# A change to a kernel

A Trainium2 kernel in Tile. Each change is traced through the code before it is run; then its result is given, and at the end why.

## The reference

~~~python
import jax, jax.numpy as jnp
from jax import lax
import numpy as np
D_MODEL = 1024
BATCH = 1
SEQ = 1024
DEPTH = 1
GRID_W = 64
HEAD_DIM = 64
D_MIX = D_MODEL
A_HEADS = 8
A_KV_HEADS = 2
B_HEADS = 8
A_WIDTH = A_HEADS * HEAD_DIM
A_KV_WIDTH = A_KV_HEADS * HEAD_DIM
B_WIDTH = B_HEADS * HEAD_DIM
SPLITS = (A_WIDTH, A_KV_WIDTH, A_KV_WIDTH, A_WIDTH, B_WIDTH, B_WIDTH, B_WIDTH, B_WIDTH)
D_IN = sum(SPLITS)
Q_BLOCK = 128
AXIS_DIM = HEAD_DIM // 2
ROPE_PAIRS = AXIS_DIM // 2
ROPE_THETA = 10000.0
NA_KH = 8
NA_KW = 16
NA_COL_BLOCK = 16
NA_BAND = NA_COL_BLOCK + NA_KW
EPS = 1e-6
kernel_name = "hymba_gqa_axialrope_natten_encoder"
def _rmsnorm(x, gain):
    x32 = x.astype(jnp.float32)
    y = x32 * lax.rsqrt(jnp.mean(x32 * x32, axis=-1, keepdims=True) + EPS)
    return (y * gain.astype(jnp.float32)).astype(x.dtype)
def _axial_rope_tables(seq, dtype):
    t = jnp.arange(seq, dtype=jnp.int32)
    row = (t // GRID_W).astype(jnp.float32)
    col = (t % GRID_W).astype(jnp.float32)
    inv = ROPE_THETA ** (-jnp.arange(ROPE_PAIRS, dtype=jnp.float32) * (2.0 / AXIS_DIM))
    ang_r = row[:, None] * inv[None, :]
    ang_c = col[:, None] * inv[None, :]
    ang = jnp.concatenate([ang_r, ang_r, ang_c, ang_c], axis=-1)
    return jnp.cos(ang)[:, None, :].astype(dtype), jnp.sin(ang)[:, None, :].astype(dtype)
def _rotate_half_axial(x):
    shp = x.shape
    xr = x.reshape(shp[:-1] + (2, 2, ROPE_PAIRS))
    x1 = xr[..., 0, :]
    x2 = xr[..., 1, :]
    return jnp.stack([-x2, x1], axis=-2).reshape(shp)
def _gqa_blocked(q, k, v):
    b, s, h, d = q.shape
    hk = k.shape[2]
    g = h // hk
    nb = s // Q_BLOCK
    qb = q.reshape(b, nb, Q_BLOCK, hk, g, d).transpose(1, 0, 2, 3, 4, 5)
    scale = d ** -0.5
    def block(qi):
        sc = jnp.einsum('bqkgd,bskd->bkgqs', qi, k).astype(jnp.float32) * scale
        p = jax.nn.softmax(sc, axis=-1).astype(v.dtype)
        return jnp.einsum('bkgqs,bskd->bqkgd', p, v)
    o = lax.map(block, qb)
    return o.transpose(1, 0, 2, 3, 4, 5).reshape(b, s, h * d)
def _neighbourhood_attn(q, k, v, rpb):
    b, s, h, d = q.shape
    rows = s // GRID_W
    kh = min(NA_KH, rows)
    n_cb = GRID_W // NA_COL_BLOCK
    qg = q.reshape(b, rows, GRID_W, h, d)
    kg = k.reshape(b, rows, GRID_W, h, d)
    vg = v.reshape(b, rows, GRID_W, h, d)
    c = np.arange(GRID_W)
    col_start = np.clip(c - NA_KW // 2, 0, GRID_W - NA_KW)
    band_start = np.clip(np.arange(n_cb) * NA_COL_BLOCK - NA_KW // 2, 0, GRID_W - NA_BAND)
    band_cols = band_start[:, None] + np.arange(NA_BAND)[None, :]
    qc = c.reshape(n_cb, NA_COL_BLOCK)
    qcs = col_start.reshape(n_cb, NA_COL_BLOCK)
    kc = band_cols[:, None, :]
    col_valid = (kc >= qcs[..., None]) & (kc < qcs[..., None] + NA_KW)
    col_idx = np.clip(kc - qc[..., None] + (NA_KW - 1), 0, 2 * NA_KW - 2)
    rpb_col = rpb[:, :, col_idx]
    mask = jnp.asarray(col_valid[:, :, None, :])
    scale = d ** -0.5
    def row_block(args):
        r, q_row = args
        r0 = jnp.clip(r - kh // 2, 0, rows - kh)
        k_rows = lax.dynamic_slice_in_dim(kg, r0, kh, axis=1)
        v_rows = lax.dynamic_slice_in_dim(vg, r0, kh, axis=1)
        k_band = jnp.take(k_rows, band_cols, axis=2)
        v_band = jnp.take(v_rows, band_cols, axis=2)
        qb = q_row.reshape(b, n_cb, NA_COL_BLOCK, h, d)
        sc = jnp.einsum('bjqhd,bkjchd->bhjqkc', qb, k_band).astype(jnp.float32) * scale
        row_idx = r0 + jnp.arange(kh) - r + (NA_KH - 1)
        bias = rpb_col[:, row_idx].transpose(0, 2, 3, 1, 4)
        sc = jnp.where(mask, sc + bias.astype(jnp.float32), -jnp.inf)
        p = jax.nn.softmax(sc, axis=(-2, -1)).astype(v.dtype)
        o = jnp.einsum('bhjqkc,bkjchd->bjqhd', p, v_band)
        return o.reshape(b, GRID_W, h * d)
    o = lax.map(row_block, (jnp.arange(rows), qg.transpose(1, 0, 2, 3, 4)))
    return o.transpose(1, 0, 2, 3).reshape(b, s, h * d)
def setup_inputs(seed: int = 0) -> dict:
    key = jax.random.key(seed)
    ks = jax.random.split(key, 9)
    x = jax.random.normal(ks[0], (BATCH, SEQ, D_MODEL), jnp.float32)
    norm_gain = 1.0 + 0.02 * jax.random.normal(ks[1], (DEPTH, D_MODEL), jnp.float32)
    w_in = jax.random.normal(ks[2], (DEPTH, D_MODEL, D_IN), jnp.float32) * D_MODEL ** -0.5
    q_norm_a = 1.0 + 0.02 * jax.random.normal(ks[3], (DEPTH, HEAD_DIM), jnp.float32)
    k_norm_a = 1.0 + 0.02 * jax.random.normal(ks[4], (DEPTH, HEAD_DIM), jnp.float32)
    na_rpb = 0.02 * jax.random.normal(ks[5], (DEPTH, B_HEADS, 2 * NA_KH - 1, 2 * NA_KW - 1), jnp.float32)
    w_out = jax.random.normal(ks[6], (DEPTH, D_MIX, D_MODEL), jnp.float32) * D_MIX ** -0.5
    final_norm_gain = 1.0 + 0.02 * jax.random.normal(ks[7], (D_MODEL,), jnp.float32)
    return {"x": x, "norm_gain": norm_gain, "w_in": w_in, "q_norm_a": q_norm_a,
            "k_norm_a": k_norm_a, "na_rpb": na_rpb, "w_out": w_out,
            "final_norm_gain": final_norm_gain}
def reference(x, norm_gain, w_in, q_norm_a, k_norm_a, na_rpb, w_out, final_norm_gain):
    b, s, _ = x.shape
    cos, sin = _axial_rope_tables(s, x.dtype)
    split_at = [int(v) for v in np.cumsum(SPLITS)[:-1]]
    for l in range(DEPTH):
        h = _rmsnorm(x, norm_gain[l])
        proj = h @ w_in[l]
        q_a, k_a, v_a, g_a, q_b, k_b, v_b, g_b = jnp.split(proj, split_at, axis=-1)
        q_a = _rmsnorm(q_a.reshape(b, s, A_HEADS, HEAD_DIM), q_norm_a[l])
        k_a = _rmsnorm(k_a.reshape(b, s, A_KV_HEADS, HEAD_DIM), k_norm_a[l])
        q_a = q_a * cos + _rotate_half_axial(q_a) * sin
        k_a = k_a * cos + _rotate_half_axial(k_a) * sin
        v_a = v_a.reshape(b, s, A_KV_HEADS, HEAD_DIM)
        o_a = _gqa_blocked(q_a, k_a, v_a) * jax.nn.silu(g_a)
        o_b = _neighbourhood_attn(q_b.reshape(b, s, B_HEADS, HEAD_DIM),
                                  k_b.reshape(b, s, B_HEADS, HEAD_DIM),
                                  v_b.reshape(b, s, B_HEADS, HEAD_DIM), na_rpb[l])
        o_b = o_b * jax.nn.silu(g_b)
        mixed = jnp.concatenate([o_a, o_b], axis=-1)
        x = x + mixed @ w_out[l]
    return _rmsnorm(x, final_norm_gain)
_drawn_inputs = setup_inputs
def setup_inputs(seed=0):
    import zlib
    import numpy as np
    out = dict(_drawn_inputs(seed))
    spreads = {}
    factors = {'norm_gain': 8.0,
     'q_norm_a': 8.0,
     'k_norm_a': 8.0,
     'na_rpb': 34.614,
     'final_norm_gain': 8.194}
    for name, (base, spread) in spreads.items():
        noise = np.random.default_rng([zlib.crc32(name.encode()), seed]).standard_normal(out[name].shape)
        drawn = base * np.exp(spread * noise) if base else spread * noise
        out[name] = __import__('jax').numpy.asarray(drawn.astype(out[name].dtype))
    for name, factor in factors.items():
        out[name] = (out[name] * factor).astype(out[name].dtype)
    return out
~~~

## The kernel

This version passes the check below.

~~~python
from contextlib import ExitStack
import numpy as np
import concourse.bass as bass
import concourse.tile as tile
from concourse import mybir
from concourse._compat import with_exitstack
F32 = mybir.dt.float32
F16 = mybir.dt.float16
BF16 = mybir.dt.bfloat16
AF = mybir.ActivationFunctionType
OP = mybir.AluOpType
AX = mybir.AxisListType
PSUM = bass.MemoryType.PSUM
P = 128
KC = 8
NU = 8
GC = 256
NH = 8
D = 64
NX = 4
SKEW_A, SKEW_B = 4, 5
FILL_A = [(4, 4.2), (7, 3.4)]
FILL_A_END = 3
FILL_B = [(12, 3.4), (24, 3), (2, 2.5)]
FILL_B_END = 3
SPLIT_AT = (26, 27, 29, 31, 39, 55, 56)
PREP = {2: 4, 3: 0, 4: 2, 12: 0, 13: 0}
NEG = -1.0e38
EPS = 1e-6
LN_P = 14.0 * float(np.log(2.0))
AREA = 34816
SLOTS = {"both": (16384, 2048, 4), "qc": (24576, 2048, 2), "stg1": (28672, 2048, 3), "stg": (16384, 2048, 4),
         "t": (0, 1536, 5), "ptb": (7680, 1536, 5), "ob": (15360, 1024, 1), "th": (22528, 10240, 2), "y": (22528, 2048, 1),
         "p32": (AREA + 14336, 1536, 2)}
BIAS = {(0, 0): ("ar", 16384), (0, 1): ("rq", 8192), (1, 0): 0, (1, 1): 1}
KVA, QA, QB, KB, VB, GA, GB = 0, 1, 3, 5, 7, 11, 9
ROW0 = [min(max(r - 4, 0), 8) for r in range(16)]
class Flow:
    def __init__(self):
        self.slot = 0
        self.due = {}
        self.queue = []
        self.credit = 0.0
    def at(self, delay, pos, fn, *a):
        self.due.setdefault((self.slot + delay, pos), []).append((fn, a))
    def run(self, pos):
        for fn, a in self.due.pop((self.slot, pos), []):
            fn(*a)
    def add(self, *gens):
        self.queue += gens
    def fill(self, n):
        self.credit += n
        while self.credit >= 1.0 and self.queue:
            try:
                next(self.queue[0])
                self.credit -= 1.0
            except StopIteration:
                self.queue.pop(0)
        if not self.queue:
            self.credit = 0.0
    def step(self, n, first=None, second=None, last=None):
        self.run("pre")
        if first:
            first()
        self.run("mid")
        if second:
            second()
        self.run("post")
        self.fill(n)
        if last:
            last()
        self.run("end")
        self.slot += 1
@with_exitstack
def kernel_body(ctx: ExitStack, tc: tile.TileContext, x: bass.AP, w: bass.AP, wo: bass.AP,
                              gain_in: bass.AP, gain_out: bass.AP, qk_gain: bass.AP, rpb: bass.AP,
                              rope: bass.AP, colmask: bass.AP, headmask: bass.AP, out: bass.AP):
    nc = tc.nc
    act, dve, pool, pe, sp = nc.scalar, nc.vector, nc.gpsimd, nc.tensor, nc.sync
    one = ctx.enter_context(tc.tile_pool(name="one", bufs=1))
    wraw = ctx.enter_context(tc.tile_pool(name="wraw", bufs=2))
    whl = ctx.enter_context(tc.tile_pool(name="whl", bufs=2))
    tiny = ctx.enter_context(tc.tile_pool(name="tiny", bufs=8))
    ps_s = ctx.enter_context(tc.tile_pool(name="ps_s", bufs=2, space=PSUM))
    ps_v = ctx.enter_context(tc.tile_pool(name="ps_v", bufs=2, space=PSUM))
    ps_p = ctx.enter_context(tc.tile_pool(name="ps_p", bufs=2, space=PSUM))
    ctx.enter_context(tc.manual_schedule(engines={pe.engine}))
    fl = Flow()
    at = fl.at
    def dap(t, off, ap):
        return bass.AP(tensor=t.tensor, offset=t.offset + off, ap=ap)
    def rows_of(t, u, width, off, n):
        return dap(t, 8 * u * width + off, [[64 * width, 16], [width, 8], [1, n]])
    ar = one.tile([P, 17, 512], F32, name="ar").rearrange("p a b -> p (a b)")
    rq = one.tile([P, 9, 512], F32, name="rq").rearrange("p a b -> p (a b)")
    def carve(store, off, shape, dt):
        n = 4 if dt == F32 else 2
        t = store[:, off // 4:off // 4 + int(np.prod(shape)) * n // 4]
        t = t if n == 4 else t.bitcast(dt)
        if len(shape) == 1:
            return t
        names = "abcdef"[:len(shape)]
        return t.rearrange(f"p ({' '.join(names)}) -> p {' '.join(names)}", **dict(zip(names, shape)))
    def area(off, shape, dt):
        return carve(ar, off, shape, dt)
    turn = {}
    def slot(kind, shape, dt):
        off, size, n = SLOTS[kind]
        k = turn[kind] = turn.get(kind, -1) + 1
        off += k % n * size
        return area(off, shape[1:], dt) if off < AREA else carve(rq, off - AREA, shape[1:], dt)
    def w4(i, shape, dt, name):
        if i >= 4:
            return area((i - 4) * 4096, shape[1:], dt)
        return one.tile(shape, dt, tag=f"w{i}", name=name)
    def r6(i, shape, dt, name):
        if i >= 2:
            return carve(rq, (i - 2) * 6144, shape[1:], dt)
        return one.tile(shape, dt, tag=f"r{i}", name=name)
    def tn(name, n=1, tag="t"):
        return tiny.tile([P, n], F32, tag=tag, name=name)
    raw, wp, late, x2 = {}, {}, {}, {}
    def load_w(g):
        raw[g] = wraw.tile([P, KC, GC], F32, tag="raw", name=f"raw{g}")
        if g in gate:
            pool.tensor_copy(raw[g][:, 0, :1], xr[gate[g]][:, 1:])
        pool.dma_start(raw[g], w[g] if g < 13 else wo[g - 13])
    xts, gate = [], {}
    ones = area(0, [P], F32)[:1]
    grow = one.tile([P, 1024], F32, tag="gain", name="gain_i")[:1]
    gain = ps_s.tile([P, 1024], F32, tag="s", name="gain_p")
    dve.memset(ones, 1.0)
    mh = one.tile([P, NU], F32, name="mh")
    pool.memset(mh, -0.5)
    qkg = one.tile([P, 4, D], F32, name="qkg")
    def load_x(u):
        xts.append(w4(u % NX, [P, 1024], F32, f"x{u}"))
        (act if u == 0 else sp).dma_start(xts[u], rows_of(x, u, 1024, 0, 1024))
    sp.dma_start(grow, dap(gain_in, 0, [[1024, 1], [1, 1024]]))
    load_x(0)
    for c in range(2):
        cs = slice(c * 512, (c + 1) * 512)
        pe.matmul(gain[:, cs], ones, grow[:, cs], start=True, stop=True)
    raw[0] = wraw.tile([P, KC, GC], F32, tag="raw", name="raw0")
    for i in range(2):
        sp.dma_start(raw[0][:, 4 * i:4 * i + 4], w[0, :, 4 * i:4 * i + 4])
    load_x(1)
    raw[1] = wraw.tile([P, KC, GC], F32, tag="raw", name="raw1")
    def load_w1(*cs):
        for i in cs:
            sp.dma_start(raw[1][:, 2 * i:2 * i + 2], w[1, :, 2 * i:2 * i + 2])
    load_w1(*range(2))
    sm = one.tile([P, 96], F32, name="sm")
    S_, RC, EC = 0, 17, 34
    GX, GXI, GQ, GK, SCA = 51, 52, 53, 54, 55
    SCB, NSB, FB, VF = 56, 58, 60, 62
    G2 = 70
    NSA, SHA = 80, 81
    def col(i, n=1):
        return sm[:, i:i + n]
    def scale_gain():
        dve.tensor_reduce(out=col(GXI), in_=gain, axis=AX.X, op=OP.max, apply_absolute_value=True)
        dve.tensor_scalar(col(GXI), col(GXI), 1e-30, 2.0 ** -10, op0=OP.max, op1=OP.mult)
        dve.reciprocal(col(GX), col(GXI))
    tabs = one.tile([P, 4, NU, D], F32, tag="klo", name="tabs")
    def tables_in():
        sp.dma_start(qkg, dap(qk_gain, 0, [[0, P], [D, 4], [1, D]]))
        for k in range(2):
            sp.dma_start(tabs[:, k], rope[k])
    def tables():
        for k, dst in ((0, GQ), (2, GK)):
            dve.tensor_reduce(out=col(dst), in_=qkg[:, k, :], axis=AX.X, op=OP.max, apply_absolute_value=True)
            dve.tensor_scalar(col(dst), col(dst), 1e-30, 2.0 ** -12, op0=OP.max, op1=OP.mult)
        dve.tensor_tensor(col(SCA), col(GQ), col(GK), op=OP.mult)
        dve.tensor_scalar(col(SCA), col(SCA), 0.125, None, op0=OP.mult)
        dve.tensor_scalar(col(NSA), col(SCA), -1.0, None, op0=OP.mult)
        dve.tensor_scalar(col(SHA), col(SCA), 1e-30, -1.0 / LN_P, op0=OP.max, op1=OP.mult)
        dve.reciprocal(col(SHA), col(SHA))
        for dst in (GQ, GK):
            dve.reciprocal(col(dst), col(dst))
        for k in range(4):
            dve.tensor_scalar(qkg[:, k, :], qkg[:, k, :], col(GQ if k < 2 else GK), None, op0=OP.mult)
    def scale_tab(k):
        pool.tensor_tensor(tabs[:, k], tabs[:, k % 2], qkg[:, k:k + 1, :].to_broadcast([P, NU, D]), op=OP.mult)
    hT = [one.tile([P, KC, 1024], F16, tag=f"hT{i}", name=f"hT{i}") for i in range(2)]
    xhl, xr = {}, {}
    def x_sq(u, e):
        xhl[u] = one.tile([P, 2, 1024], F16, tag=f"m{u % 4}", name=f"xhl{u}")
        xr[u] = tn(f"xs{u}", 2, "xs")
        junk = xhl[u][:, 0].bitcast(BF16)
        if e is act:
            act.activation(junk, xts[u], AF.Square, accum_out=xr[u][:, :1])
        else:
            dve.tensor_tensor_reduce(out=junk, in0=xts[u], in1=xts[u], scale=1.0, scalar=0.0, op0=OP.mult,
                                     op1=OP.add, accum_out=xr[u][:, :1])
    def x_rs(u):
        t = xr[u]
        dve.tensor_scalar(t[:, :1], t[:, :1], 1.0 / 1024, EPS, op0=OP.mult, op1=OP.add)
        pool.tensor_tensor(t[:, 1:], t[:, :1], mh[:, :1], op=OP.pow)
        pool.tensor_tensor(t[:, 1:], t[:, 1:], col(GX), op=OP.mult)
    def x_y(u):
        dve.scalar_tensor_tensor(xts[u], xts[u], xr[u][:, 1:], gain, op0=OP.mult, op1=OP.mult)
        act.activation(xhl[u][:, 0], xts[u], AF.Copy)
        x_t(u, 0)
    def x_lo(u, e):
        e.tensor_tensor(xhl[u][:, 1], xts[u], xhl[u][:, 0], op=OP.subtract)
        x_t(u, 1)
    def x_t(u, i):
        sp.dma_start_transpose(hT[i][:, :, u * P:(u + 1) * P], xhl[u][:, i])
    ahead = []
    def proj_tile(name):
        return ahead.pop(0) if ahead else ps_p.tile([P, 2, GC], F32, tag="pj", name=name)
    wss = {}
    def prep_a(g):
        if g < 15:
            t = whl.tile([P, 2, KC, GC], F16, tag="whl", name=f"whl{g}")
        else:
            if g == 15:
                late["w"] = one.tile([P, 2, 2, KC, GC], F16, tag="hT0", name="whl15")
            t = late["w"][:, g - 15]
        wp[g] = (t[:, 0], t[:, 1])
        wss[g] = tn(f"wss{g}", 1, "ws")
        if g:
            act.activation(wp[g][0].bitcast(BF16), raw[g], AF.Square, accum_out=wss[g])
            return
        late["half"] = tn("wssh", 1, "ws")
        act.activation(wp[g][0][:, :4].bitcast(BF16), raw[g][:, :4], AF.Square, accum_out=late["half"])
    def prep_a2(g):
        dve.tensor_tensor_reduce(out=wp[g][0][:, 4:].bitcast(BF16), in0=raw[g][:, 4:], in1=raw[g][:, 4:], scale=1.0,
                                 scalar=late["half"], op0=OP.mult, op1=OP.add, accum_out=wss[g])
    def prep_b(g):
        pt = ahead.append(proj_tile(f"wt{g}")) or ahead[-1]
        top = [a.bitcast(BF16)[:, 1:2] for a in (mh[:, :1], wss[g])]
        pe.matmul(pt[:, 0, :1], top[0].to_broadcast([P, P]), top[1], start=True, stop=True)
        dve.tensor_scalar(wss[g], pt[:, 0, :1], -2.0 ** -27, 1e-30, op0=OP.mult, op1=OP.add)
        pool.tensor_tensor(col(S_ + g), wss[g], mh[:, :1], op=OP.pow)
    def prep_c(g):
        for i in range(0, KC, KC // 2):
            s = slice(i, i + KC // 2)
            act.activation(wp[g][0][:, s], raw[g][:, s], AF.Copy, scale=col(S_ + g))
    def prep_d(g):
        ready.add(g)
        n = KC if g == 0 else KC // 2
        for i in range(0, KC, n):
            s = slice(i, i + n)
            dve.scalar_tensor_tensor(wp[g][1][:, s], raw[g][:, s], col(S_ + g), wp[g][0][:, s], op0=OP.mult, op1=OP.subtract)
        if g > 1:
            prep_e(g)
        if g > 14:
            t = wraw.tile([P, 2, 1024], F32, tag="raw", name=f"x2{g}")
            for i in range(2):
                x2[2 * g - 26 + i] = t[:, i]
                load_x2(2 * g - 26 + i)
    ready = set()
    def prep_e(g):
        dve.reciprocal(col(RC + g), col(S_ + g))
        if g < 13:
            dve.tensor_scalar(col(RC + g), col(RC + g), col(GXI), None, op0=OP.mult)
        if g in (KVA, QA, QA + 1):
            t = col(EC + g)
            dve.reciprocal(t, col(RC + g))
            dve.tensor_tensor(t, t, t, op=OP.mult)
            dve.tensor_scalar(t, t, EPS, None, op0=OP.mult)
        if g >= GB and g < 13:
            dve.tensor_scalar(col(G2 + g - GB), col(RC + g), 0.5, None, op0=OP.mult)
        if g == KB + 1:
            fin_scales()
        if g == GB + 1:
            vfac()
    pend = []
    def prep(g):
        d = PREP.get(g, 1)
        at(d + 1, "pre", prep_a, g)
        at(d + 2, "mid", pend.append, g)
    def sums_now():
        while pend:
            g = pend.pop(0)
            prep_b(g)
            at(1, "pre", prep_c, g)
            at(1, "post", prep_d, g)
            if g + 2 < 17:
                at(2, "pre", load_w, g + 2)
    def fin_scales():
        for hh in range(2):
            t = col(SCB + hh)
            dve.tensor_tensor(t, col(RC + QB + hh), col(RC + KB + hh), op=OP.mult)
            dve.tensor_scalar(t, t, 2.0 ** 28 / 8, None, op0=OP.mult)
            dve.tensor_scalar(col(NSB + hh), t, -1.0, None, op0=OP.mult)
        dve.reciprocal(col(FB, 2), col(SCB, 2))
    def vfac():
        for hh in range(2):
            t = tn(f"vf{hh}", 1, "ws")
            dve.tensor_tensor(t, col(RC + VB + hh), col(G2 + hh), op=OP.mult)
            dve.tensor_scalar(col(VF + 4 * hh, 4), t.to_broadcast([P, 4]), 2.0 ** 14, None, op0=OP.mult)
    def chunks(ops, n, then=None):
        for i in range(0, len(ops), n):
            for o in ops[i:i + n]:
                pe.matmul(*o[0], **o[1])
            if i + n >= len(ops):
                (then or sums_now)()
            elif 2 * i + 2 * n == len(ops) == 24 and n == 3:
                sums_now()
            yield
    def proj_pair(g, up, lhs, evac):
        pt = proj_tile(f"pj{g}_{up}")
        assert g in ready
        hi, lo = wp[g]
        trips = ((0, hi), (0, lo), (1, hi))
        if (g, up) in ((KVA, 0), (QA, 0)):
            seq = [(k, a, b) for a, b in ((0, hi), (1, hi), (0, lo)) for k in range(KC)]
        else:
            seq = [(k, a, b) for k in range(KC) for a, b in trips]
        for i in range(2):
            ops = [((pt[:, i], lhs(a, k, 2 * up + i), b[:, k]), dict(start=n == 0, stop=n == 23))
                   for n, (k, a, b) in enumerate(seq)]
            yield from chunks(ops, 6, (lambda: evac(pt)) if i else None)
    def from_h(a, k, u):
        return hT[a][:, k, u * P:(u + 1) * P]
    kTa = r6(0, [P, NU, 3, P], F16, "kTa")
    va = r6(1, [P, NU, 2, 2, D], F16, "va")
    qTa = [carve(rq, 8192 * i, [NU, 4, P], F16) for i in range(2)]
    klo1 = carve(rq, 16384, [NU, P], F16)
    def norm_rope(g, up, src, nh, kq, done):
        n = 2 * nh
        s3 = src.rearrange("p a (h d) -> p a h d", d=D)
        if g == KVA:
            both = slot("both", [P, 2, 2, nh, D], F32)
        else:
            both = w4((0, 1, 8, 9)[up] if g == QA + 1 else 4 + up, [P, 2, 2, nh, D], F32, f"qn{g}_{up}")
        qn, t2 = both[:, 0], both[:, 1]
        sq = t2
        t = tiny.tile([P, 2, NU], F32, tag="t8", bufs=4, name=f"nt{g}_{up}")
        def a():
            act.activation(qn, s3, AF.Copy)
            act.activation(sq, s3, AF.Square)
        def b():
            dve.tensor_reduce(out=t[:, 0, :n], in_=sq.rearrange("p a h d -> p (a h) d"), axis=AX.X, op=OP.add)
            dve.tensor_scalar(t[:, 0, :n], t[:, 0, :n], 1.0 / D, col(EC + g), op0=OP.mult, op1=OP.add)
            pool.tensor_tensor(t[:, 1, :n], t[:, 0, :n], mh[:, :n], op=OP.pow)
        def c():
            rs = t[:, 1, :n].rearrange("p (a h) -> p a h", a=2)[:, :, :, None].to_broadcast([P, 2, nh, D])
            dve.tensor_tensor(qn, qn, rs, op=OP.mult)
            C = tabs[:, 2 * kq, 2 * up:2 * up + 2, None, :].to_broadcast([P, 2, nh, D])
            Sn = tabs[:, 2 * kq + 1, 2 * up:2 * up + 2, None, :].to_broadcast([P, 2, nh, D])
            for a0, b0 in ((0, 32), (32, 0)):
                pool.tensor_tensor(t2[:, :, :, a0:a0 + 32], qn[:, :, :, b0:b0 + 32], Sn[:, :, :, a0:a0 + 32],
                                   op=OP.mult)
            qc = slot("qc", [P, 2, nh, D], F32)
            dve.tensor_tensor(qc, qn, C, op=OP.mult)
            pool.tensor_tensor(qn, qc, t2, op=OP.add)
        at(1, "pre", a)
        at(1, "mid", b)
        at(1, "post", c)
        done(qn)
    def qa_gen(hh, up):
        def evac(pt):
            g = QA + hh
            stg = slot("stg1", [P, 2, 4, P], F16)
            a, b = (0, D) if hh == 0 else (D, 0)
            def fin(q):
                at(2, "pre", lambda: act.activation(stg[:, :, :, a:a + D], q, AF.Copy))
                at(2, "mid", lambda: dve.tensor_tensor(stg[:, :, :, b:b + D], q, stg[:, :, :, a:a + D], op=OP.subtract))
                def tr():
                    sp.dma_start_transpose(qTa[hh][:, 2 * up:2 * up + 2].rearrange("p i h t -> p (i h) t"),
                                           stg.rearrange("p i a b -> p (i a b)"))
                at(2, "post", tr)
            norm_rope(g, up, pt, 4, 0, fin)
        yield from proj_pair(QA + hh, up, from_h, evac)
    def kva_gen(up):
        def evac(pt):
            both = slot("stg1", [P, 8, P], F16)
            stg, stg_l = both[:, :6].rearrange("p (i a) b -> p i a b", a=3), both[:, 6:]
            vs = pt[:, :, P:].rearrange("p a (h d) -> p a h d", d=D)
            at(1, "pre", lambda: act.activation(va[:, 2 * up:2 * up + 2, :, 0, :], vs, AF.Copy, scale=2.0 ** -14))
            def vlo():
                for i in range(2):
                    dve.scalar_tensor_tensor(va[:, 2 * up + i, :, 1, :], vs[:, i], 2.0 ** -14,
                                             va[:, 2 * up + i, :, 0, :], op0=OP.mult, op1=OP.subtract)
            at(1, "mid", vlo)
            def fin(k):
                def hi():
                    act.activation(stg[:, :, :2, :D], k, AF.Copy)
                    act.activation(stg[:, :, :2, D:], k, AF.Copy)
                at(2, "pre", hi)
                def lo():
                    for h, to in ((0, stg[:, :, 2]), (1, stg_l)):
                        dve.tensor_tensor(to.rearrange("p i (e d) -> p i e d", d=D),
                                          k[:, :, h, None, :].to_broadcast([P, 2, 2, D]),
                                          stg[:, :, h].rearrange("p i (e d) -> p i e d", d=D), op=OP.subtract)
                at(2, "mid", lo)
                def tr():
                    sp.dma_start_transpose(kTa[:, 2 * up:2 * up + 2].rearrange("p i a t -> p (i a) t"),
                                           both[:, :6].rearrange("p a b -> p (a b)"))
                    sp.dma_start_transpose(klo1[:, 2 * up:2 * up + 2], stg_l.rearrange("p a b -> p (a b)"))
                at(2, "post", tr)
            norm_rope(KVA, up, pt[:, :, :P], 2, 1, fin)
        yield from proj_pair(KVA, up, from_h, evac)
    qTb = [[one.tile([P, 4, 4, P], F16, tag=f"q{i}{R}", name=f"qTb{i}{R}") for R in range(2)] for i in range(2)]
    khh = one.tile([P, NH, 1024], F16, tag="khh", name="khh")
    def qb_gen(hh, up):
        def evac(pt):
            stg = slot("stg", [P, 2, 2, 2, 2, D], F16)
            p4 = pt.rearrange("p a (h e d) -> p a h e d", e=2, d=D)
            def hi():
                for e in range(2):
                    act.activation(stg[:, :, :, e, e, :], p4[:, :, :, e, :], AF.Copy, scale=2.0 ** -14)
            def lo():
                for e in range(2):
                    for i in range(2):
                        dve.scalar_tensor_tensor(stg[:, i, :, e, 1 - e, :], p4[:, i, :, e, :], 2.0 ** -14,
                                                 stg[:, i, :, e, e, :], op0=OP.mult, op1=OP.subtract)
                j = 2 * up % 4
                sp.dma_start_transpose(qTb[hh][up // 2][:, j:j + 2].rearrange("p j h t -> p (j h) t"),
                                       stg.rearrange("p i a b c d -> p (i a b c d)"))
            at(1, "pre", hi)
            at(1, "mid", lo)
        yield from proj_pair(QB + hh, up, from_h, evac)
    khs = {}
    def kb_gen(hh, pr, R):
        if "klo" not in late:
            late["klo"] = one.tile([P, 4, 1024], F16, tag="klo", name="klo")
        klo = late["klo"]
        hi, lo = wp[KB + hh]
        pt = proj_tile(f"kb{hh}_{pr}_{R}").rearrange("p a b -> p (a b)")
        ops = []
        for k in range(KC):
            for a, b in ((0, hi), (1, hi), (0, lo)):
                ops.append(((pt, b[:, k, pr * P:(pr + 1) * P], hT[a][:, k, R * 512:(R + 1) * 512]),
                            dict(start=len(ops) == 0, stop=len(ops) == 23)))
        def evac():
            if R == 0:
                khs[0] = slot("stg", [P, 1024], F16)
            kt = khs[0]
            cs = slice(R * 512, (R + 1) * 512)
            pp = 2 * hh + pr
            at(1, "pre", lambda: act.activation(kt[:, cs], pt, AF.Copy, scale=2.0 ** -14))
            at(1, "mid", lambda: dve.scalar_tensor_tensor(klo[:, pp, cs], pt, 2.0 ** -14, kt[:, cs],
                                                          op0=OP.mult, op1=OP.subtract))
            if R == 1:
                def cp():
                    for e in range(2):
                        for half in range(2):
                            sp.dma_start(khh[half * D:(half + 1) * D, 2 * pp + e], kt[e * D:(e + 1) * D])
                at(1, "post", cp)
        yield from chunks(ops, 3, evac)
    vb = [carve(rq, 0, [NU, 4, 2, D], F16), area(24576, [NU, 4, 2, D], F16)]
    def vb_gen(hh, up):
        def evac(pt):
            v = vb[hh][:, 2 * up:2 * up + 2]
            p4 = pt.rearrange("p a (h d) -> p a h d", d=D)
            at(1, "pre", lambda: act.activation(v[:, :, :, 0, :], p4, AF.Copy, scale=2.0 ** -14))
            def lo():
                for i in range(2):
                    dve.scalar_tensor_tensor(v[:, i, :, 1, :], p4[:, i], 2.0 ** -14, v[:, i, :, 0, :],
                                             op0=OP.mult, op1=OP.subtract)
            at(1, "mid", lo)
        yield from proj_pair(VB + hh, up, from_h, evac)
    mixA, mixB = {}, {}
    def g_gen(g, up, mix, cols, isb):
        def evac(pt):
            th = slot("th", [P, 2, GC], F32)
            at(1, "pre", lambda: act.activation(th, pt, AF.Tanh, scale=col(G2 + g - GB)))
            m = mix[up][:, :, cols]
            def mul():
                if isb:
                    dve.scalar_tensor_tensor(m, th, 1.0, pt, op0=OP.add, op1=OP.mult)
                    ready.add((up, cols.start))
                    return
                dve.scalar_tensor_tensor(th, th, 1.0, pt, op0=OP.add, op1=OP.mult)
                dve.scalar_tensor_tensor(m, th, col(G2 + g - GB), m, op0=OP.mult, op1=OP.mult)
                ready.add(("a", up, cols.start))
            at(1, "mid", mul)
            if g == GA + 1 and up == 3:
                at(1, "post", alloc_x2)
        yield from proj_pair(g, up, from_h, evac)
    def group(g, gens):
        def first(gen):
            prep(g + 1)
            yield from gen
        return [first(gens[0]) if g < 16 else gens[0], *gens[1:]]
    pv, sums, pts, hls = {}, {}, {}, {}
    def a_qk(i, hh, u, h):
        s = ps_s.tile([P, 1024], F32, tag="s", name=f"s{hh}_{u}_{h}")
        q = qTa[hh][:, u, h]
        for c in range(2):
            pe.matmul(s[:, c * 512:(c + 1) * 512], q, kTa[:, 4 * c:4 * c + 4, hh], start=True, stop=False)
        for c in range(2):
            pe.matmul(s[:, c * 512:(c + 1) * 512], q, klo1[:, 4 * c:4 * c + 4] if hh else kTa[:, 4 * c:4 * c + 4, 2],
                      start=False, stop=True)
        if h == 0:
            sums[hh, u] = tn(f"sum{hh}_{u}", 4, "sum")
        nm = tn(f"nm{hh}_{u}_{h}")
        hl = w4(2 + i % 3, [P, 2, 1024], F16, f"p{hh}_{u}_{h}")
        p32 = w4(i % 2, [P, 1024], F32, f"p32{hh}_{u}_{h}")
        dve.tensor_tensor_reduce(out=p32, in0=s, in1=col(SHA).to_broadcast([P, 1024]), scale=col(NSA), scalar=3e38,
                                 op0=OP.add, op1=OP.min, accum_out=nm)
        act.activation(hl[:, 0], s, AF.Exp, bias=nm, scale=col(SCA))
        act.activation(p32, s, AF.Exp, bias=nm, scale=col(SCA), accum_out=sums[hh, u][:, h:h + 1])
        hls[hh, u, h] = (hl, p32)
    def a_lo(i, hh, u, h):
        hl, p32 = hls.pop((hh, u, h))
        dve.tensor_tensor(hl[:, 1], p32, hl[:, 0], op=OP.subtract)
        if i % 4 == 3:
            pt = one.tile([P, 16, P], F16, tag="gain", name=f"pt{hh}_{u}_{h}")
        else:
            pt = w4(5 + i % 4, [P, 16, P], F16, "pt")
        sp.dma_start_transpose(pt, hl.rearrange("p a b -> p (a b)"))
        pts[hh, u, h] = pt
    def a_pv(i, hh, u, h):
        if h == 0:
            pv[hh, u] = ps_v.tile([P, 512], F32, tag="pv", name=f"pv{hh}_{u}")[:, :4 * D].rearrange("p (h d) -> p h d", d=D)
        o = pv[hh, u][:, h]
        pt = pts.pop((hh, u, h))
        for kt in range(8):
            pe.matmul(o, pt[:, kt], va[:, kt, hh, 0], start=kt == 0, stop=False)
            pe.matmul(o, pt[:, kt], va[:, kt, hh, 1], start=False, stop=False)
            pe.matmul(o, pt[:, 8 + kt], va[:, kt, hh, 0], start=False, stop=kt == 7)
        if h == 3:
            def evac():
                sm4 = sums[hh, u]
                dve.reciprocal(sm4, sm4)
                dve.tensor_scalar(sm4, sm4, col(RC + KVA), 2.0 ** 14, op0=OP.mult, op1=OP.mult)
                m = mixA[u // 2][:, u % 2, hh * GC:(hh + 1) * GC].rearrange("p (h d) -> p h d", d=D)
                dve.tensor_tensor(m, pv[hh, u], sm4[:, :, None].to_broadcast([P, 4, D]), op=OP.mult)
            at(1, "mid", evac)
    bias = {}
    masks = (colmask, headmask)
    def load_bias(ty, hh):
        to = BIAS[ty, hh]
        b = bias[ty, hh] = (r6(to, [P, 4, 384], F32, f"bias{hh}") if isinstance(to, int) else
                            carve({"ar": ar, "rq": rq}[to[0]], to[1], [4, 384], F32))
        m = slot("th", [P, 384], F32)
        sp.dma_start(b, rpb[hh])
        sp.dma_start(m, masks[ty])
        dve.scalar_tensor_tensor(b, b, col(FB + hh), m[:, None, :].to_broadcast([P, 4, 384]), op0=OP.mult, op1=OP.add)
    def keys(u):
        a = max(u - 1, 0)
        return a, min(u + 1, NU - 1) - a + 1
    banks = []
    def bank(kind):
        if not banks:
            two = [ps_s.tile([P, 2, 512], F32, tag="s", name=f"sb{i}") for i in range(2)]
            banks.extend(t[:, i] for t in two for i in range(2))
            banks.extend(ps_v.tile([P, 512], F32, tag="pv", name=f"pvb{i}") for i in range(2))
        k = turn[kind] = turn.get(kind, -1) + 1
        return banks[k % 3 if kind == "sb" else 3 + k % 3]
    def b_qk(i, u, h):
        hh, h4i = divmod(h, 4)
        a, n = keys(u)
        w = n * P
        ks = slice(a * P, a * P + w)
        s = bank("sb")[:, :w]
        q = qTb[hh][u // 4][:, u % 4, h4i]
        r0 = (h % 2) * D
        pe.matmul(s, q, khh[:, h, ks], start=True, stop=False)
        pe.matmul(s, q[r0:r0 + D], late["klo"][r0:r0 + D, h // 2, ks], start=False, stop=True)
        if h == 0:
            sums["b", u] = tn(f"sumb{u}", NH, "sumb")
        t, p32 = slot("t", [P, w], F32), slot("p32", [P, w], F32)
        hl = t.bitcast(F16).rearrange("p (a b) -> p a b", a=2)
        b = bias[int(0 < u < NU - 1), hh][:, h4i, (a - u + 1) * P:(a - u + 1 + n) * P]
        mx = tn(f"mx{u}_{h}")
        dve.tensor_tensor_reduce(out=t, in0=s, in1=b, scale=1.0, scalar=-3e38,
                                 op0=OP.add, op1=OP.max, accum_out=mx)
        dve.tensor_scalar(mx, mx, col(NSB + hh), LN_P, op0=OP.mult, op1=OP.add)
        act.activation(p32, t, AF.Exp, bias=mx, scale=col(SCB + hh), accum_out=sums["b", u][:, h:h + 1])
        act.activation(hl[:, 0], t, AF.Exp, bias=mx, scale=col(SCB + hh))
        hls["b", u, h] = (hl, p32)
    def b_lo(i, u, h):
        hl, t = hls.pop(("b", u, h))
        dve.tensor_tensor(hl[:, 1], t, hl[:, 0], op=OP.subtract)
        pt = slot("ptb", [P, 2 * keys(u)[1], P], F16)
        sp.dma_start_transpose(pt, hl.rearrange("p a b -> p (a b)"))
        pts["b", u, h] = pt
    def b_pv(i, u, h):
        hh = h // 4
        a, n = keys(u)
        if h % 4 == 0:
            pv["b", u, hh] = bank("pvb")[:, :4 * D].rearrange("p (h d) -> p h d", d=D)
        o = pv["b", u, hh][:, h % 4]
        pt = pts.pop(("b", u, h))
        for c in range(n):
            pe.matmul(o, pt[:, c], vb[hh][:, a + c, h % 4, 0], start=c == 0, stop=False)
            pe.matmul(o, pt[:, c], vb[hh][:, a + c, h % 4, 1], start=False, stop=False)
            pe.matmul(o, pt[:, n + c], vb[hh][:, a + c, h % 4, 0], start=False, stop=c == n - 1)
        if h % 4 == 3:
            def evac():
                assert (u // 2, hh * GC) in ready
                s4 = sums["b", u][:, 4 * hh:4 * hh + 4]
                dve.reciprocal(s4, s4)
                dve.tensor_tensor(s4, s4, col(VF + 4 * hh, 4), op=OP.mult)
                ot = slot("ob", [P, 4, D], F32)
                dve.tensor_tensor(ot, pv["b", u, hh], s4[:, :, None].to_broadcast([P, 4, D]), op=OP.mult)
                m = mixB[u // 2][:, u % 2, hh * GC:(hh + 1) * GC].rearrange("p (h d) -> p h d", d=D)
                pool.tensor_tensor(m, m, ot, op=OP.mult)
                ready.add(("b", u, hh))
            at(1, "mid", evac)
    mT, rws, osp = {}, {}, {}
    def mixed(u):
        return mixA[u // 2][:, u % 2], mixB[u // 2][:, u % 2]
    def os_a(u):
        assert all({("b", u, c), ("a", u // 2, c * GC)} <= ready for c in range(2))
        t = rws[u] = tn(f"os{u}", 4, "os")
        hl = one.tile([P, 2, 1024], F16, tag=f"q{u % 2}0", name=f"mhl{u}")
        osp[u] = [hl[:, 0], hl[:, 1]]
        for i, m in enumerate(mixed(u)):
            act.activation(osp[u][0][:, i * 512:(i + 1) * 512].bitcast(BF16), m, AF.Square, accum_out=t[:, i:i + 1])
        dve.tensor_tensor(t[:, 0:1], t[:, 0:1], t[:, 1:2], op=OP.add)
        dve.tensor_scalar(t[:, 0:1], t[:, 0:1], 2.0 ** -30, 1e-36, op0=OP.mult, op1=OP.add)
        pool.tensor_tensor(t[:, 2:3], t[:, 0:1], mh[:, :1], op=OP.pow)
    def os_b(u):
        t, (hi, lo) = rws[u], osp[u]
        for i, m in enumerate(mixed(u)):
            act.activation(hi[:, i * 512:(i + 1) * 512], m, AF.Copy, scale=t[:, 2:3])
        dve.reciprocal(t[:, 3:4], t[:, 2:3])
        for i, m in enumerate(mixed(u)):
            c = slice(i * 512, (i + 1) * 512)
            dve.scalar_tensor_tensor(lo[:, c], m, t[:, 2:3], hi[:, c], op0=OP.mult, op1=OP.subtract)
    def os_c(u):
        mT[u] = [m.bitcast(F16).rearrange("p (a b) -> p a b", b=P) for m in mixed(u)]
        for k in range(2):
            sp.dma_start_transpose(mT[u][k], osp[u][k])
    def alloc_x2():
        c = one.tile([P, 4, 1024], F32, tag="hT1", name="x2b")
        for u in range(4):
            x2[u] = c[:, u]
        load_x2(0)
        load_x2(1)
    def more_x2():
        for u in (2, 3):
            pool.tensor_copy(x2[u][:, :1], x2[1][:, :1])
            load_x2(u)
    def load_x2(u):
        pool.dma_start(x2[u], rows_of(x, u, 1024, 0, 1024))
    def out_gen(jobs, done=()):
        pt = proj_tile(f"po{jobs[0][0]}_{jobs[0][1]}")
        rw = tn(f"rw{jobs[0][0]}_{jobs[0][1]}", 2, "rw")
        def add():
            for i, (u, g) in enumerate(jobs):
                cs = slice((g - 13) * GC, (g - 12) * GC)
                dve.scalar_tensor_tensor(x2[u][:, cs], pt[:, i], rw[:, i:i + 1], x2[u][:, cs], op0=OP.mult, op1=OP.add)
        def then():
            at(1, "mid", add)
            if jobs[-1] == (1, 13):
                at(1, "post", more_x2)
            for u, h in done:
                at(1, "post", fin_a, u, h)
                if h:
                    at(1, "post", fin_b, u)
        for i, (u, g) in enumerate(jobs):
            dve.tensor_tensor(rw[:, i:i + 1], rws[u][:, 3:4], col(RC + g), op=OP.mult)
            assert g in ready
            hi, lo = wp[g]
            seq = [(mT[u][a][:, k], b[:, k]) for k in range(KC) for a, b in ((0, hi), (0, lo), (1, hi))]
            yield from chunks([((pt[:, i], l, r), dict(start=n == 0, stop=n == 23))
                               for n, (l, r) in enumerate(seq)], 6, then if i == len(jobs) - 1 else None)
    fts = {}
    def fin_a(u, h):
        if h == 0:
            fts[u] = (tn(f"of{u}", 4, "of"), slot("y", [P, 2, 512], BF16))
        t, y = fts[u]
        act.activation(y[:, h], x2[u][:, h * 512:(h + 1) * 512], AF.Square, accum_out=t[:, h:h + 1])
    def fin_b(u):
        t = fts[u][0]
        dve.tensor_tensor(t[:, 2:3], t[:, 0:1], t[:, 1:2], op=OP.add)
        dve.tensor_scalar(t[:, 2:3], t[:, 2:3], 1.0 / 1024, EPS, op0=OP.mult, op1=OP.add)
        pool.tensor_tensor(t[:, 3:], t[:, 2:3], mh[:, :1], op=OP.pow)
        for h in range(2):
            cs = slice(h * 512, (h + 1) * 512)
            dve.scalar_tensor_tensor(x2[u][:, cs], x2[u][:, cs], t[:, 3:], gout[:, cs], op0=OP.mult, op1=OP.mult)
            (act if u == 7 and h else sp).dma_start(rows_of(out, u, 1024, h * 512, 512), x2[u][:, cs])
    UP = range(4)
    PAIR = 8.0
    with tc.manual_schedule(engines={act.engine, dve.engine, pool.engine, sp.engine}):
        x_sq(0, act)
        scale_gain()
        prep_a(0)
        load_w1(2, 3)
        x_rs(0)
        x_y(0)
        prep_a2(0)
        prep_b(0)
        x_sq(1, act)
        prep_c(0)
        x_rs(1)
        load_x(2)
        x_lo(0, dve)
        x_y(1)
        load_x(3)
        prep_a(1)
        x_lo(1, pool)
        prep_d(0)
        tables_in()
        x_sq(2, act)
        load_x(4)
        x_rs(2)
        load_x(5)
        prep_e(0)
        x_sq(3, act)
        x_y(2)
        x_rs(3)
    k, q = [kva_gen(up) for up in UP], group(1, [qa_gen(0, up) for up in UP])
    fl.add(k[0], q[0], k[1], q[1], k[2], k[3], q[2], q[3], *group(2, [qa_gen(1, up) for up in UP]))
    fl.step(PAIR)
    prep_b(1)
    prep_c(1)
    x_y(3)
    x_lo(3, dve)
    x_sq(4, act)
    tables()
    scale_tab(2)
    x_rs(4)
    x_y(4)
    x_lo(4, dve)
    x_lo(2, dve)
    x_sq(5, act)
    x_rs(5)
    load_x(6)
    scale_tab(0)
    x_y(5)
    prep_d(1)
    x_sq(6, act)
    x_lo(5, dve)
    x_rs(6)
    x_y(6)
    x_lo(6, dve)
    load_x(7)
    scale_tab(3)
    x_sq(7, dve)
    prep_e(1)
    gate[2] = 6
    scale_tab(1)
    x_rs(7)
    x_y(7)
    load_w(2)
    gate[3] = 5
    x_lo(7, dve)
    load_w(3)
    for p in range(11):
        fl.step(PAIR)
    fl.add(*group(3, [qb_gen(0, up) for up in UP]))
    fl.add(*group(4, [qb_gen(1, up) for up in UP]))
    fl.add(*group(5, [kb_gen(0, pr, R) for pr in range(2) for R in range(2)]))
    fl.add(*group(6, [kb_gen(1, pr, R) for pr in range(2) for R in range(2)]))
    def bias_gen():
        at(8, "pre", load_bias, 0, 0)
        return
        yield
    fl.add(bias_gen())
    fl.add(*group(7, [vb_gen(0, up) for up in UP]))
    fl.add(*group(8, [vb_gen(1, up) for up in UP]))
    for up in UP:
        mixA[up] = one.tile([P, 2, 512], F32, tag=f"m{up}", name=f"mA{up}")
    def run_units(units, skew, qk, lo, pvf, n, hooks=None, drain=True):
        m = len(units)
        for i in range(m + (skew if drain else 0)):
            first = (lambda: qk(i, *units[i])) if i < m else None
            second = (lambda: lo(i - 1, *units[i - 1])) if 1 <= i <= m else None
            last = (lambda: pvf(i - skew, *units[i - skew])) if i >= skew else None
            if hooks:
                hooks(i)
            fl.step(n(i), first, second, last)
    ua = [(hh, u, h) for hh in range(2) for u in range(NU) for h in range(4)]
    def rates(head, rest):
        per = [r for n, r in head for _ in range(n)]
        return lambda i: per[i] if i < len(per) else rest
    n_head = sum(n for n, _ in FILL_A)
    mid = (6 * 32 - sum(n * r for n, r in FILL_A) - FILL_A_END * SKEW_A) / (64 - n_head) + 0.02
    run_units(ua, SKEW_A, a_qk, a_lo, a_pv, rates(FILL_A + [(64 - n_head, mid)], FILL_A_END))
    fl.fill(1000)
    gout = one.tile([P, 1024], F32, tag="gain", name="gain_o")
    sp.dma_start(gout, dap(gain_out, 0, [[0, P], [1, 1024]]))
    for up in UP:
        mixB[up] = w4(up, [P, 2, 512], F32, f"mB{up}")
    fl.add(*group(9, [g_gen(9, up, mixB, slice(0, GC), True) for up in UP]))
    fl.add(*group(10, [g_gen(10, up, mixB, slice(GC, 512), True) for up in UP]))
    ga = [[g_gen(GA + i, up, mixA, slice(i * GC, i * GC + GC), False) for up in UP] for i in range(2)]
    fl.add(*group(11, ga[0][:2]), *ga[1][:2], *ga[0][2:], *group(12, ga[1][2:]))
    ub = [(u, h) for u in range(NU) for h in range(NH)]
    def hooks(i):
        for k, (ty, hh) in enumerate(((0, 1), (1, 0), (1, 1))):
            if i == k:
                load_bias(ty, hh)
    for g in range(13, 17):
        fl.add(*group(g, [out_gen([(2 * up, g), (2 * up + 1, g)],
                                  [(2 * up + i, (g - 14) // 2) for i in range(2)] if g % 2 == 0 else ())
                          for up in range(2)]))
    def out_row(u):
        last = ([out_gen([(u, 15), (u, 16)], [(u, 1)])] if u < NU - 1 else
                [out_gen([(u, 15)]), out_gen([(u, 16)], [(u, 1)])])
        return out_gen([(u, 13), (u, 14)], [(u, 0)]), *last
    def hooks2(i):
        hooks(i)
        for u, k in enumerate(SPLIT_AT):
            if i - SKEW_B == k:
                at(1, "post", os_a, u)
                at(2, "pre", os_b, u)
                at(3, "pre", os_c, u)
    fl.add(*out_row(4))
    run_units(ub, SKEW_B, b_qk, b_lo, b_pv, rates(FILL_B, FILL_B_END), hooks2)
    fl.step(0)
    os_a(7)
    os_b(7)
    while fl.queue:
        fl.step(PAIR)
    os_c(7)
    for u in range(5, NU):
        fl.add(*out_row(u))
        while fl.queue:
            fl.step(PAIR)
    for _ in range(3):
        fl.step(0)
def _columns():
    perm = np.array([a * 32 + h * 16 + i for h in range(2) for a in range(2) for i in range(16)])
    qa = np.concatenate([h * 64 + perm for h in range(8)])
    ka = 512 + np.concatenate([h * 64 + perm for h in range(2)])
    va = np.arange(640, 768)
    seg = lambda a: np.arange(a, a + 512)
    cols = np.concatenate([ka, va, qa, seg(1280), seg(1792), seg(2304), seg(2816), seg(768)])
    return cols, perm
def _shape_tables():
    t = np.arange(1024)
    inv = (10000.0 ** (-np.arange(16, dtype=np.float32) * np.float32(2.0 / 32))).astype(np.float32)
    ang = np.concatenate([(t // 64).astype(np.float32)[:, None] * inv, (t % 64).astype(np.float32)[:, None] * inv], 1)
    c, s = np.cos(ang).astype(np.float32), np.sin(ang).astype(np.float32)
    cos = np.concatenate([c, c], 1)
    sin = np.concatenate([-s, s], 1)
    order = t.reshape(16, 8, 8).transpose(1, 0, 2).reshape(8, 128)
    rope = np.stack([a[order].transpose(1, 0, 2) for a in (cos, sin)])
    r0 = np.array(ROW0)
    kr = np.arange(16)
    rows = (kr[None] >= r0[:, None]) & (kr[None] < r0[:, None] + 8)
    c, k24 = np.arange(8), np.arange(24)
    inner = (k24[None] >= c[:, None]) & (k24[None] < c[:, None] + 16)
    cm = np.stack([rows[:, None, None, :, None] & m.reshape(1, 8, 3, 1, 8) for m in (np.ones((8, 24), bool), inner)], axis=2)
    return np.ascontiguousarray(rope, dtype=np.float32), np.where(cm, 0.0, NEG).astype(np.float32).reshape(128, 768)
def _spread_bias(rpb):
    dr = np.clip(np.arange(16)[None] - np.arange(16)[:, None] + 7, 0, 14)
    dc = (np.arange(24)[None] - np.arange(8)[:, None] + 7).reshape(8, 3, 8)
    b = rpb[:, dr[:, None, None, :, None], dc[None, :, :, None, :]]
    return b.reshape(2, 4, 128, 384).transpose(0, 2, 1, 3)
def _layout(x, norm_gain, w_in, q_norm_a, k_norm_a, na_rpb, w_out, final_norm_gain):
    cols, perm = _columns()
    rope, cm = _shape_tables()
    swap = np.concatenate([perm[32:], perm[:32]])
    w = np.asarray(w_in)[0][:, cols].reshape(8, 128, 13, 256).transpose(2, 1, 0, 3)
    wo = np.asarray(w_out)[0].reshape(8, 128, 4, 256).transpose(2, 1, 0, 3)
    q, k = np.asarray(q_norm_a)[0], np.asarray(k_norm_a)[0]
    return {
        "x": np.asarray(x)[0], "w": w, "wo": wo, "gain_in": np.asarray(norm_gain)[0],
        "gain_out": np.asarray(final_norm_gain), "qk_gain": np.stack([q[perm], q[swap], k[perm], k[swap]]),
        "rpb": _spread_bias(np.asarray(na_rpb)[0]), "rope": rope, "colmask": cm[:, :384], "headmask": cm[:, 384:],
    }
_INS = ["x", "w", "wo", "gain_in", "gain_out", "qk_gain", "rpb", "rope", "colmask", "headmask"]
_OUTS = [((1, 1024, 1024), "float32")]
def kernel(**inputs):
    import concourse.bacc as _bacc
    import concourse.tile as _tile
    from concourse import mybir as _mybir
    from concourse.bass_utils import run_bass_kernel_spmd as _run
    laid = _layout(**inputs)
    nc = _bacc.Bacc("TRN2", target_bir_lowering=False, num_devices=1)
    arrays, args = {}, []
    for name in _INS:
        a = np.ascontiguousarray(laid[name])
        arrays[f"in_{name}_dram"] = a
        args.append(nc.dram_tensor(f"in_{name}_dram", a.shape, _mybir.dt.from_np(a.dtype), kind="ExternalInput").ap())
    for i, (shape, dtype) in enumerate(_OUTS):
        dt = _mybir.dt.from_np(np.dtype(dtype))
        args.append(nc.dram_tensor(f"out_{i}_dram", shape, dt, kind="ExternalOutput").ap())
    args[-1] = args[-1][0]
    with _tile.TileContext(nc, schedule_with_timeline_sim=True) as tc:
        kernel_body(tc, *args)
    r = _run(nc, [arrays], core_ids=[0])
    return r.results[0]["out_0_dram"]
~~~

## The check

Each version is built for the chip and then run in the instruction-level simulator with its race detector on. The run must end, and the outputs must be finite and agree with the reference within bounds. A version can fail by a data race, a semaphore race, a deadlock, NaN or inf, wrong values, a read of memory that it has not written, or a refusal by the build. The simulator fills memory that was never written with NaN and refuses most reads of bytes that still belong to an earlier tile. Tile gives a tile its slot at its first write; tiles of one tag take their slots in the order in which the code first writes them, while other ready work may be reordered; a deadlock over slots is found when the kernel is built.

## Change 1, to the kernel above

~~~diff
--- before.py
+++ after.py
@@ -29,10 +29,11 @@
 EPS = 1e-6
 LN_P = 14.0 * float(np.log(2.0))
 AREA = 34816
-SLOTS = {"both": (16384, 2048, 4), "qc": (24576, 2048, 2), "stg1": (28672, 2048, 3), "stg": (16384, 2048, 4),
-         "t": (0, 1536, 5), "ptb": (7680, 1536, 5), "ob": (15360, 1024, 1), "th": (22528, 10240, 2), "y": (22528, 2048, 1),
+RING = 5
+SLOTS = {"both": (16384, 2048, 4), "qc": (24576, 2048, 2), "stg1": (28672, 2048, 3), "stg": (18432, 2048, 3),
+         "t": (0, 1536, 5), "ptb": (7680, 1536, 5), "ob": (15360, 1024, 1), "th": (16384, 16384, 2), "y": (16384, 2048, 1),
          "p32": (AREA + 14336, 1536, 2)}
-BIAS = {(0, 0): ("ar", 16384), (0, 1): ("rq", 8192), (1, 0): 0, (1, 1): 1}
+BIAS = {(0, 0): ("ar", 18432), (0, 1): ("rq", 8192), (1, 0): 0, (1, 1): 1}
 KVA, QA, QB, KB, VB, GA, GB = 0, 1, 3, 5, 7, 11, 9
 ROW0 = [min(max(r - 4, 0), 8) for r in range(16)]
 class Flow:
@@ -91,7 +92,7 @@
         return bass.AP(tensor=t.tensor, offset=t.offset + off, ap=ap)
     def rows_of(t, u, width, off, n):
         return dap(t, 8 * u * width + off, [[64 * width, 16], [width, 8], [1, n]])
-    ar = one.tile([P, 17, 512], F32, name="ar").rearrange("p a b -> p (a b)")
+    ar = one.tile([P, 25, 512], F32, name="ar").rearrange("p a b -> p (a b)")
     rq = one.tile([P, 9, 512], F32, name="rq").rearrange("p a b -> p (a b)")
     def carve(store, off, shape, dt):
         n = 4 if dt == F32 else 2
@@ -102,7 +103,7 @@
         names = "abcdef"[:len(shape)]
         return t.rearrange(f"p ({' '.join(names)}) -> p {' '.join(names)}", **dict(zip(names, shape)))
     def area(off, shape, dt):
-        return carve(ar, off, shape, dt)
+        return carve(ar, off + 16384, shape, dt)
     turn = {}
     def slot(kind, shape, dt):
         off, size, n = SLOTS[kind]
@@ -110,9 +111,7 @@
         off += k % n * size
         return area(off, shape[1:], dt) if off < AREA else carve(rq, off - AREA, shape[1:], dt)
     def w4(i, shape, dt, name):
-        if i >= 4:
-            return area((i - 4) * 4096, shape[1:], dt)
-        return one.tile(shape, dt, tag=f"w{i}", name=name)
+        return carve(ar, i * 4096, shape[1:], dt)
     def r6(i, shape, dt, name):
         if i >= 2:
             return carve(rq, (i - 2) * 6144, shape[1:], dt)
@@ -490,12 +489,12 @@
         if h == 0:
             sums[hh, u] = tn(f"sum{hh}_{u}", 4, "sum")
         nm = tn(f"nm{hh}_{u}_{h}")
-        hl = w4(2 + i % 3, [P, 2, 1024], F16, f"p{hh}_{u}_{h}")
-        p32 = w4(i % 2, [P, 1024], F32, f"p32{hh}_{u}_{h}")
-        dve.tensor_tensor_reduce(out=p32, in0=s, in1=col(SHA).to_broadcast([P, 1024]), scale=col(NSA), scalar=3e38,
-                                 op0=OP.add, op1=OP.min, accum_out=nm)
-        act.activation(hl[:, 0], s, AF.Exp, bias=nm, scale=col(SCA))
+        o = 4096 * (i % RING)
+        hl, p32 = carve(ar, o, [2, 1024], F16), carve(ar, o + 2048, [1024], F32)
+        dve.tensor_tensor_reduce(out=hl[:, 1].bitcast(BF16), in0=s, in1=col(SHA).to_broadcast([P, 1024]), scale=col(NSA),
+                                 scalar=3e38, op0=OP.add, op1=OP.min, accum_out=nm)
         act.activation(p32, s, AF.Exp, bias=nm, scale=col(SCA), accum_out=sums[hh, u][:, h:h + 1])
+        at(0, "post", lambda: act.activation(hl[:, 0], p32, AF.Copy))
         hls[hh, u, h] = (hl, p32)
     def a_lo(i, hh, u, h):
         hl, p32 = hls.pop((hh, u, h))
@@ -503,7 +502,7 @@
         if i % 4 == 3:
             pt = one.tile([P, 16, P], F16, tag="gain", name=f"pt{hh}_{u}_{h}")
         else:
-            pt = w4(5 + i % 4, [P, 16, P], F16, "pt")
+            pt = carve(ar, 4096 * RING + 2048 + 4096 * (i % 4), [16, P], F16)
         sp.dma_start_transpose(pt, hl.rearrange("p a b -> p (a b)"))
         pts[hh, u, h] = pt
     def a_pv(i, hh, u, h):
@@ -527,8 +526,10 @@
     masks = (colmask, headmask)
     def load_bias(ty, hh):
         to = BIAS[ty, hh]
+        if not bias:
+            turn["th"] = 0
         b = bias[ty, hh] = (r6(to, [P, 4, 384], F32, f"bias{hh}") if isinstance(to, int) else
-                            carve({"ar": ar, "rq": rq}[to[0]], to[1], [4, 384], F32))
+                            (area(to[1], [4, 384], F32) if to[0] == "ar" else carve(rq, to[1], [4, 384], F32)))
         m = slot("th", [P, 384], F32)
         sp.dma_start(b, rpb[hh])
         sp.dma_start(m, masks[ty])
~~~

### Trace

**Step 1. The hunks.**
- Constants: `RING = 5`. `stg` becomes (18432, 2048, 3), `th` (16384, 16384, 2) and `y` (16384, 2048, 1). `BIAS[0,0]` moves to 18432.
- `ar` grows from 17 to 25 rows of 2048 bytes, and `area` adds 16384 to its offset.
- `w4` always carves `ar` at `i * 4096`. The tags `w0` to `w3` disappear.
- `a_qk`: `hl` and `p32` become overlapping views. The reduce writes its junk to `hl[:, 1]` as BF16. The second Exp becomes a Copy queued with `at(0, "post", ...)`.
- `a_lo`: `pt` moves to `ar` bytes 22528 + 4096*(i%4) for i%4 in 0..2.
- `load_bias`: sets `turn["th"] = 0` before the first bias, and goes through `area`.

**Step 2. Space and address map.** `ar` was 34816 bytes and is now 51200, a growth of 16384. Four 4096-byte tags are gone, so the net change is 0. For i >= 4 the old `area((i-4)*4096)` and the new `ar` byte i*4096 coincide, since `area` adds 16384. The highest area use is `th` slot 1 at 32768..34816, which is `ar` 49152..51200, exactly the end. `slot` still compares `off < AREA` before the shift, so `p32` for part B still goes to `rq`. Nothing is out of bounds.

**Step 3. Do the x buffers survive without tags?** `load_x(u)` now overwrites `ar` 4096*(u%4) with only code order to rely on. `load_x(4)` comes after `x_lo(0, dve)`, `load_x(5)` after `x_lo(1, pool)`, `load_x(6)` after `x_lo(2, dve)`, and `load_x(7)` after `x_lo(3, dve)`. Each old reader is written before its overwriter, so the tracked WAR dependency orders them. `ones` is at `ar` 16384..16896, past x3's end at 16384. This closes.

**Step 4. The `norm_rope` scratch.** QA+1 uses w4 indices 0, 1, 8, 9. The twelve steps before part A give 8 chunks each, so `qa_gen(1, up)` evacuates in slots 8, 9, 10, 11. Its `qn` is last read two slots later: 10, 11, 12, 13. Part A starts in slot 12.
Indices 0 and 1 (`ar` 0..8192) are finished before `a_qk(0)`. Index 8 (`ar` 32768..36864) is last read in slot 12, while `pt` for i=2 is first written in slot 15. Index 9 (`ar` 36864..40960) is out of reach of the ring and `pt`. The first `stg` (area 18432, `ar` 34816) is written in slot 14 after the first `qb_gen` evacuates in slot 13 (4.2 + 4.2 credit). This is in order.

**Step 5. The ring of part A.** With o = 4096*(i%5), `hl` is o..o+4096 and `p32` is o+2048..o+6144.

| i | hl | p32 |
|---|---|---|
| 0 | 0..4096 | 2048..6144 |
| 1 | 4096..8192 | 6144..10240 |
| 4 | 16384..20480 | 18432..22528 |
| 5 | 0..4096 | 2048..6144 |

`p32(0)`'s upper half is `hl(1)[:, 0]`. Does the copy into `hl(1)[:, 0]` destroy `p32(0)` before `a_lo(0)` reads it? In step 1 `first` is `a_qk(1)`: junk at 6144..8192 and Exp to 6144..10240, neither touching 4096..6144. Then `second` is `a_lo(0)`, which reads `p32(0)`. Only then does `self.run("post")` issue the Copy to 4096..6144. `at(0, "post", ...)` was called inside `first`, so its key (slot, "post") is still unpopped. The lambda closes over that call's own `hl` and `p32`. The order holds.

**Step 6. Older ring contents.** Exp(i) covers `hl0` of slot (i+1)%5, last filled by unit i-4. That unit's transpose is issued in `a_lo(i-4)`, step i-3, so it precedes step i. The junk of i covers `hl[:, 1]` of i-5, transposed in step i-4. Middle trip i=34: slot 4, `p32` 18432..22528, stopping exactly at the first `pt` byte. Last trip i=63: slot 3, `hl` 12288..16384; its Copy is at the "post" of step 63 and `a_lo(63)` runs in step 64. All overlaps are between views of one tile, written in the intended order, so Tile's access history supplies the waits.

**Step 7. The in-place subtract.** `dve.tensor_tensor(hl[:, 1], p32, hl[:, 0], ...)` writes F16 element j at byte 2j of the same region where F32 element j is read at byte 4j. Is an unread input overwritten? Writing element j touches the input word of index j//2 <= j, already read in an ascending stream. The Trainium skill warns that an overlap breaks in a 2-port mode, where the second port starts halfway. It also says `tensor_tensor` has no 2-port mode, and the fp32 input excludes 2x_1P. The stream is therefore a single ascending one and the values are right. Both SBUF inputs start at partition 0.

**Step 8. The statistic and the Copy.** `nm` stays an F32 accumulator output; only the discarded stream is BF16, as in `x_sq`. If `nm` were rounded, the row shift would change equally in `p32` and in its sum, so it would cancel in the division; the 2^14 target leaves a factor of nearly four under the F16 maximum. The junk is overwritten by Exp, which also waits on `nm`. The Copy reads F32 probabilities and rounds to F16; `lo` is still `p32 - hi`. Both halves of `hl` are written before the transpose, so no NaN fill is read.

**Step 9. `pt`.** The three carved slots are `ar` 22528..34816, area 6144..18432. Unit i is written in step i+1 and read by `a_pv` at the end of step i+4; unit i+4 is written in step i+5. `stg` starts at area 18432, the exact boundary.

**Step 10. `stg` with three slots.** A projection takes 8 chunks and at most 4.2 chunks run per part-A step, so an evacuation comes about every two steps. A `qb` slot is consumed one step after it is allocated. A `kb` slot is held over R=0 and R=1, but one slot serves that whole pair, and the next pair takes the next slot. Three are enough. `bias[0,0]` at 18432..24576 replaces `stg` only after `at(8, "pre", ...)`, beyond the last `kb` copy at delay 1.

**Step 11. `th`, `y` and bias.** With `turn["th"] = 0` the first mask takes k=1, area 32768..34304. That avoids slot 0 at 16384..18432, where `pt` i%4==2 is live. The later masks take k=2, 3, 4 in part B, after part A has drained. In part B, `t` 0..7680, `ptb` 7680..15360, `ob` 15360..16384, `th`/`y` 16384..18432, `bias[0,0]` 18432..24576, `vb[1]` 24576..32768 and `th` slot 1 are disjoint. `y` shares `th` slot 0, but the output jobs queue behind every gate projection.

**Step 12. `mixB`.** `w4(0..3)` gives `ar` 0..16384, four pieces of 4096 bytes for [2, 512] F32. They are first written by the gate projections, queued after part A has drained the ring. The bitcast for `mT` takes a contiguous 512-element half, which `carve` provides.

**Step 13. Weighing.** No fault was found. The riskiest access is the Copy into `hl[:, 0]`, which lands on the previous unit's `p32`; `self.run("post")`, coming after `second()`, closes it. Next is the in-place subtract, closed by `tensor_tensor` having no 2-port mode. The forecast is a pass, with a small remainder for the overlapping operands.

Verdict before the run: it passes the check (chance of passing: 89 in 100).

### Result

The version passed the check. It also gave the right result on a Trainium2 chip.

## Why change 1 passed

A near version produced NaN or inf:

~~~text
NonfiniteError: ar_78 has 100 nonfinite elements, 0.03814697265625%
~~~

From that version to this one:

~~~diff
--- before.py
+++ after.py
@@ -495,5 +495,5 @@
                                  scalar=3e38, op0=OP.add, op1=OP.min, accum_out=nm)
         act.activation(p32, s, AF.Exp, bias=nm, scale=col(SCA), accum_out=sums[hh, u][:, h:h + 1])
-        act.activation(hl[:, 0], p32, AF.Copy)
+        at(0, "post", lambda: act.activation(hl[:, 0], p32, AF.Copy))
         hls[hh, u, h] = (hl, p32)
     def a_lo(i, hh, u, h):
~~~

The riskiest place is the rounded copy into `hl[:, 0]`. For every unit i with i % 5 > 0 it writes 2048 bytes that are also the upper half of `p32(i-1)`: `hl(1)[:, 0]` is bytes 4096..6144 and `p32(0)` is 2048..6144. The line `at(0, "post", lambda: act.activation(hl[:, 0], p32, AF.Copy))` issues the copy after `second()`, so `a_lo(i-1)` has already read `p32(i-1)`; the dependency Tile then records is a write after a read.

In the near version the copy stood inside `a_qk(i)`, which `step` runs as `first`, before `a_lo(i-1)`. The subtract then read pairs of F16 probabilities as F32 words. The later F16 supplies the sign and exponent: a probability of 7.5 or more (pattern 0x4780 and up) becomes at least 65536, beyond F16, so inf in `hl[:, 1]` is likely.

The message fits. It names `ar`, and 100 elements at 0.03814697% means an access of 262144 = 128 × 2048 elements, the size of `hl` or `pt`; likely the transpose after the subtract, though the instruction is not named. The deciding rule comes from the code: program order decides which value a reader gets, and tracked dependencies keep that order even when it is the wrong one.

The trace in hindsight. The forecast was right. Step 5 decided it: it found that `hl(1)[:, 0]` is the upper half of `p32(0)` and that the "post" position puts the copy behind `a_lo(0)`. The near version's failure is exactly the order that step asked about. Step 1 has a slip: the Exp that becomes a Copy is the first of the two in the code, the one into `hl[:, 0]`; the Exp into `p32` stays. Step 6's rule that Exp(i) covers `hl0` of the next slot does not hold for slot 4, as its own trip i=34 shows. Neither touches the forecast. The pass, in the simulator and on the chip, bears out steps 7 and 8: neither the overlapping in-place subtract nor the BF16 junk output spoils the result. It also bears out the remapped `stg`, `th` and `mixB` regions of steps 10 to 12.

To carry over. When scratch buffers are made to overlap inside one tile, list for each write the earlier unit whose bytes it covers, and check that this unit's last read is written earlier in the program; automatic dependencies preserve the written order, and do not correct it.
